# A change to a kernel

A Trainium2 kernel in raw Bass. Each change is traced through the code before it is run; then its result is given, and at the end why.

## The inputs

From the reference program:

~~~python
D_MODEL = 2048
BATCH = 1
SEQ = 256
DEPTH = 1
MIX_WIDTH = D_MODEL
RWKV_WIDTH = MIX_WIDTH // 2
RWKV_HEAD = 64
RWKV_HEADS = RWKV_WIDTH // RWKV_HEAD
DECAY_LORA = 64
AAA_LORA = 64
GATE_LORA = 160
RWKV_LN_EPS = 64e-5
ATT_WIDTH = MIX_WIDTH - RWKV_WIDTH
ATT_HEAD = 128
ATT_HEADS = ATT_WIDTH // ATT_HEAD
ATT_KV_HEADS = 2
IDX_HEADS = 16
IDX_HEAD = 64
TOPK_MAX = 256
Q_BLOCK = 128
ROPE_THETA = 500000.0
N_MEM = 256
CROSS_HEADS = 4
CROSS_HEAD = 128
D_FF = 4 * D_MODEL
NORM_EPS = 1e-5
RWKV_SPLITS = (RWKV_WIDTH, RWKV_WIDTH, RWKV_WIDTH, DECAY_LORA, AAA_LORA, GATE_LORA)
ATT_SPLITS = (ATT_WIDTH, ATT_KV_HEADS * ATT_HEAD, ATT_KV_HEADS * ATT_HEAD,
              IDX_HEADS * IDX_HEAD, IDX_HEAD, IDX_HEADS)
RWKV_COLS = sum(RWKV_SPLITS)
ATT_COLS = sum(ATT_SPLITS)
IN_COLS = RWKV_COLS + ATT_COLS
CHUNK = 64
N_META = 16
HEAD_DIM = 128
SB_HEADS = 8
FOX_HEADS = 8
SB_WIDTH = SB_HEADS * HEAD_DIM
FOX_WIDTH = FOX_HEADS * HEAD_DIM
MIX_WIDTH_2 = SB_WIDTH + FOX_WIDTH
def setup_inputs(seed=0):
    out = dict(first_inputs(seed))
    for name, value in second_inputs(seed + 1).items():
        if name != "x":
            out[name + "_2"] = value
    return out
def setup_inputs(seed=0):
    import zlib
    import numpy as np
    out = dict(_drawn_inputs(seed))
    spreads = {}
    factors = {'lnx_w': 3.428,
     'lnx_b': 3.432,
     'norm_cross': 7.908,
     'norm_mem': 5.568,
     'fox_q_gain_2': 5.643,
     'fox_k_gain_2': 6.148,
     'sb_out_gain_2': 8.11,
     'fox_out_gain_2': 13.262,
     'norm_ffn_2': 7.985}
    for name, (base, spread) in spreads.items():
        noise = np.random.default_rng([zlib.crc32(name.encode()), seed]).standard_normal(out[name].shape)
        drawn = base * np.exp(spread * noise) if base else spread * noise
        out[name] = jnp.asarray(drawn.astype(out[name].dtype))
    for name, factor in factors.items():
        out[name] = (out[name] * factor).astype(out[name].dtype)
    return out
~~~

## The kernel

This version passes the check below. Parts that the changes do not touch are left out, as marked.

~~~python
import numpy as np
import concourse.bass as bass
from concourse import mybir
from concourse.alu_op_type import AluOpType as ALU
from contextlib import ExitStack
FP32 = mybir.dt.float32
I32 = mybir.dt.int32
U32 = mybir.dt.uint32
FP32R = mybir.dt.float32r
ACT = mybir.ActivationFunctionType
AX = mybir.AxisListType.X
P = 128
D = 2048
SEQ = 256
TILES = SEQ // P
META = 16
CTX = META + SEQ
SLABS = D // P
FF = 4 * D
R_W, R_HEAD = 1024, 64
# ... lines 21 to 23 left out
A_W, A_HEAD, A_HEADS, A_KV = 1024, 128, 8, 2
I_HEADS, I_HEAD = 16, 64
# ... lines 26 to 32 left out
E_HEADS, E_TOP, N_KEYS = 8, 16, 128
# ... lines 34 to 43 left out
CHUNK = 512
SLOTS = 4
SLOT_SLABS = 2
PARTS = 4
AHEAD = 3
# ... lines 49 to 54 left out
class Product:
    def __init__(self, name, w, k, col0, widths, tok, per_body, lo=META, hi=CTX, row0=0, packed=False, near=False):
        self.name, self.w, self.k, self.col0, self.widths, self.tok = name, w, k, col0, widths, tok
        self.row0, self.slabs = row0, k // P
        self.per_body, self.bodies = per_body, len(widths) // per_body
        self.lo, self.hi, self.packed, self.near = lo, hi, packed, near
        self.tiles = k // (P * SLOT_SLABS)
        self.turns = self.tiles * per_body // SLOTS
# ... lines 63 to 68 left out
    def slab(self, i, c, n):
        return i * (self.per_body * self.slabs) + (self.slab0 + c * self.slabs + n)
# ... lines 71 to 73 left out
def lay_out(products):
    turn, slab, used = 0, 0, [0] * 8
# ... lines 76 to 80 left out
class Chain:
    def __init__(self, eng, sem):
        self.eng, self.sem, self.n = eng, sem, 0
    def __call__(self, ins):
        self.n += 1
        ins.then_inc(self.sem, 1)
        self.eng.wait_ge(self.sem, self.n)
        return self.n
def build(nc, A, out):
    with ExitStack() as ctx:
        sems = {}
        def sem(name):
            if name not in sems:
                sems[name] = ctx.enter_context(nc.semaphore(name))
            return sems[name]
        TOTAL = 53120
        X0 = 14816
        XN, RING = SLABS * CTX, SLOTS * SLOT_SLABS * CHUNK
# ... lines 99 to 104 stand in the diff
        for name, off, n in (("w_hi", RING, PARTS * CHUNK), ("w_lo", RING + PARTS * CHUNK, PARTS * CHUNK),
                             ("x_hi", X0, XN), ("x_lo", X0 + XN, XN),
                             ("hid_hi", BASE, FF * SEQ // 2 // P), ("hid_lo", BASE + FF * SEQ // 2 // P, FF * SEQ // 2 // P),
                             ("mem_hi", MEM_AT, TILES * D), ("mem_lo", MEM_AT + TILES * D, TILES * D),
                             ("logit_hi", LOGIT_AT, SLABS * HEADS2), ("logit_lo", LOGIT_AT + SLABS * HEADS2, SLABS * HEADS2), ("", TOTAL, 0)):
            if off > place:
                ctx.enter_context(nc.sbuf_tensor(f"space_{place}", [P, off - place], FP32))
            if n:
                parts[off] = ctx.enter_context(nc.sbuf_tensor(name, [P, n], FP32R))
# ... lines 114 to 117 left out
        def at(off, *shape):
            n = 1
            for s in shape:
                n *= s
            assert off + n <= TOTAL, (off, n)
            v = zone_all[:, off - BASE:off - BASE + n] if off >= BASE else lasting[:, off:off + n]
            assert off >= BASE or off + n <= BASE
            if len(shape) == 2:
                v = v.rearrange("p (a b) -> p a b", a=shape[0])
            if len(shape) == 3:
                v = v.rearrange("p (a b c) -> p a b c", a=shape[0], b=shape[1])
            return v
        def part_at(off, *shape):
            n = shape[0] * shape[1]
            return parts[off][:, 0:n].rearrange("p (a b) -> p a b", a=shape[0])
# ... lines 133 to 143 left out
        ident = take(P)
# ... lines 145 to 150 left out
        diag_at = top[0]
# ... lines 152 to 154 left out
        small = take(552)
# ... lines 156 to 158 left out
        base = top[0]
        assert base == BASE
        bank = lambda k: acc[:, k, :]
# ... lines 162 to 211 left out
        spots = [X0 + i * n4 for i in range(7)] + [x_rest + 3 * R_W + i * n4 for i in range(3)]
# ... lines 213 to 277 left out
        sq_k, sq_q = flat(merged)[:, 0:HEADS2 * CTX], flat(fgate)
        FOX_PIECES = [(flat(fkT)[:, a:min(a + CHUNK, HEADS2 * CTX)], sq_k[:, a:min(a + CHUNK, HEADS2 * CTX)], 1)
                      for a in range(0, HEADS2 * CTX, CHUNK)]
# ... lines 281 to 283 left out
        fox_root = spare[:, 0:4 * CHUNK].rearrange("p (k c) -> p k c", k=4)
        piece_bank = lambda i: (7, 4, 5, 6)[i % 4]
# ... lines 286 to 325 stand in the diff
            Product("in0", w("w_in"), D, 0, [CHUNK] * 2, True, 2),
            Product("cross_k", w("w_kv_cross"), D, 0, [CHUNK], False, 1, 0, SEQ),
# ... lines 328 to 344 left out
            Product("query", w("peer_w_query_2"), D, 0, [CHUNK] * 4, False, 4),
        ):
# ... lines 347 to 352 stand in the diff
        acc_free = [sem(f"acc_free{i}") for i in range(8)]
        def chunk_done(eng, g, c, i=0):
            eng.wait_ge(slab_used, g.slab(i, c, g.slabs - 1) + PARTS + 1)
# ... lines 356 to 410 left out
        def loop(eng, n, body, first=0):
            if n == first + 1:
                body(first)
            elif n > first:
                with eng.Fori(first, n) as i:
                    body(i)
# ... lines 417 to 424 left out
        s_yr0, s_lnx, s_yv, s_ysd, s_yr, s_out = (sem(n) for n in (
# ... lines 426 to 434 left out
        def places(first, second, n, ahead):
            a, b = G[first], G[second]
            if n < 2 * a.slabs + ahead:
                return first, divmod(n, a.slabs)
            return second, divmod(n - 2 * a.slabs, b.slabs)
        def hooks(first, second, calls, ahead=0):
            found = {first: {}, second: {}}
            for n, f in sorted(calls, key=lambda e: e[0]):
                name, key = places(first, second, n, ahead)
                before = found[name].get(key)
                found[name][key] = f if before is None else (lambda f=f, before=before: (before(), f()))
# ... lines 446 to 465 stand in the diff
        def _(sp):
            def load_params():
                chunk_done(sp, G["cross_v"], 0)
                sp.dma_start(w0, A["w_decay0"][0].partition_broadcast(P)).then_inc(s_par, 16)
                for n, name in enumerate(("a0", "k_k", "k_a")):
                    sp.dma_start(params[:, n], A[name][0].partition_broadcast(P)).then_inc(s_par, 16)
            def stream(g):
                rows = g.w.rearrange("(s p) n -> p s n", p=P)
                def body(i):
                    for c in range(g.per_body):
# ... lines 476 to 478 left out
                        for j in range(g.tiles):
                            slot = g.tile(i, c, j)[0]
                            if g.slab0 or c or j >= SLOTS:
                                sp.wait_ge(lo_ready, g.slab(i, c, SLOT_SLABS * (j + 1 - SLOTS)))
                            cols = bass.ds(i * (g.per_body * CHUNK) + g.col0 + c * CHUNK, width)
                            r0 = g.row0 // P + SLOT_SLABS * j
                            sp.dma_start(ring[:, slot, :, 0:width], rows[:, r0:r0 + SLOT_SLABS, cols]
                                         ).then_inc(tile_full[slot], 16)
                loop(sp, g.bodies, body)
            for t in range(TILES):
                sp.dma_start(h[:, t], A["x"][0, t * P:(t + 1) * P, :]).then_inc(s_x, 16)
            sp.wait_ge(s_rows0, 1)
            for row, rows, name in GAIN_ROWS:
                sp.dma_start(gain_rows[row:row + rows], A[name][0].rearrange("(s p) -> s p", p=P)).then_inc(s_gain, 16)
            sp.dma_start(gain_rows[BIAS_ROW:BIAS_ROW + 1, 0:HEADS2], A["b_forget_2"]).then_inc(s_gain, 16)
            for g in G.values():
                stream(g)
# ... lines 496 to 506 stand in the diff
            step = Chain(pool, s_pool)
            def keep(m, pattern, base, cm, cmp=ALU.is_ge, fill=0.0):
                return step(pool.affine_select(out=m, in_=m, pattern=pattern, base=base,
# ... lines 510 to 514 left out
            def rests(*names, after={}):
                for name in names:
                    g = G[name]
                    def body(i):
                        for c in range(g.per_body):
                            width = g.widths[c]
                            for s in range(g.slabs):
                                slot, k = g.tile(i, c, s // SLOT_SLABS)[0], s % PARTS
                                pool.wait_ge(hi_ready, g.slab(i, c, s) + 1)
                                pool.tensor_tensor(w_lo[:, k, 0:width], ring[:, slot, s % SLOT_SLABS, 0:width],
                                                   w_hi[:, k, 0:width].bitcast(FP32), ALU.subtract).then_inc(lo_ready, 1)
                                if (c, s) in after:
                                    after[c, s]()
                    loop(pool, g.bodies, body)
# ... lines 529 to 610 left out
            pool.wait_ge(lo_ready, G["mix"].slab(0, 0, 0))
            rests("mix", "cross_q", "cross_o", "up0", "down0", "up1", "down1")
            for k in range(8):
                pool.wait_ge(acc_free[k], G["fox_kv"].used0[k] + 1)
            pool.dma_start(w_logit, A["w_in_2"][0].rearrange("(s p) n -> p s n", p=P)[:, :, 7 * W2:C_IN]).then_inc(s_meta, 16)
            step(pool.memset(pick[0:HEADS2], 0.0))
            keep(pick[0:HEADS2], [[-1, HEADS2], [0, P]], 0, 1, ALU.not_equal, 1.0)
            pool.memset(ones, 1.0).then_inc(s_c2, 1)
            pool.wait_ge(s_meta, 16)
# ... lines 620 to 652 stand in the diff
            def norm_start(name, src, rows=P, xn=xn):
                act.activation(xn[0:rows, 0], src(0), ACT.Square, accum_out=ssum[0:rows, 0:1]).then_inc(s_ss, 1)
            def norm_finish(name, src, rows=P, xn=xn):
# ... lines 656 to 659 left out
                act.activation(xn[0:rows, 0], src(0), ACT.Copy, scale=var[0:rows, 0:1]).then_inc(s_xn, 1)
# ... lines 661 to 663 left out
            def hi(g, i, c, s, width=None):
                width = width or g.widths[min(c, len(g.widths) - 1)]
                slot, turn = g.tile(i, c, s // SLOT_SLABS)
# ... lines 667 to 670 left out
            def round_and_read(g, read=lambda i, c: None, before_last=None, between={}, rounded=AHEAD, at_first={}):
# ... lines 672 to 693 left out
                last_hooks, done = (between, AHEAD) if g.bodies > 1 else ({**at_first, **between}, rounded)
# ... lines 695 to 1027 left out
            def square_heads(t, kind):
                act.wait_ge(a_done, (M_FOX if kind else M_SB) + (t + 1) * HEADS2)
                junk = spare[:, t * W2:(t + 1) * W2] if kind else fgate[:, t]
                act.activation(junk, merged[:, t, kind * W2:(kind + 1) * W2], ACT.Square,
                               accum_out=ssum[:, t:t + 1]).then_inc(s_ss, 1)
# ... lines 1033 to 1035 left out
            def round_fox(c, t):
# ... lines 1037 to 1039 left out
                for j in range(4):
                    last = act.activation(foxT[0][:, 4 * c + j, t * P:(t + 1) * P], src[:, j], ACT.Copy,
                                          scale=gains[:, 5, 8 + 4 * c + j:8 + 4 * c + j + 1])
# ... lines 1043 to 1068 left out
            def read_subkeys():
                for k in range(4):
                    act.wait_ge(s_sk, k + 1)
                    act.activation(subkT[:, 4 * k:4 * k + 4], bank(4 + k).rearrange("p (j c) -> p j c", j=4), ACT.Copy).then_inc(s_skT, 1)
            round_and_read(G["out2_sb"], between={(2, 5): read_subkeys})
            first_hooks = quick_norm("ffn", G["query"], xn3, 6, xn3[:, 0, 0:CHUNK])
            def read_scores(c):
                act.wait_ge(s_sp, c + 1)
                b = 4 * (c % 2)
                act.activation(scores[:, :, c * CHUNK:(c + 1) * CHUNK], acc[:, b:b + TILES], ACT.Copy).then_inc(s_sc, 1)
            round_and_read(G["query"], reader_T("query", (pqT, pqT[:, 8:16]), SEQ),
                           between={(c + 1, 12): lambda c=c: read_scores(c) for c in range(3)}, rounded=4, at_first=first_hooks)
            read_scores(3)
            def exp_gates(hx):
# ... lines 1083 to 1104 stand in the diff
            TT, TS, STT, RED = dve.tensor_tensor, dve.tensor_scalar, dve.scalar_tensor_tensor, dve.tensor_reduce
            def norm_scale(name, eps, rows=P, width=D, src=None, xn=xn, normed=None):
                tiles = norm_tiles[name]
                if src:
                    dve.drain()
                    dve.tensor_tensor_reduce(out=xn[:, 1], in0=src(1), in1=src(1), scale=1.0, scalar=0.0, op0=ALU.mult,
                                             op1=ALU.add, accum_out=ssum[:, 1:2]).then_inc(s_ss, 1)
                dve.wait_ge(s_ss, sums0[name] + tiles)
                TS(var[0:rows, 0:tiles], ssum[0:rows, 0:tiles], 1.0 / width, eps, ALU.mult, ALU.add).then_inc(s_var, 1)
# ... lines 1114 to 1118 left out
            def rest_turned(name, dst, gain, rows=P, tiles=TILES, slabs=SLABS, off=META, slab0=0):
                for t in range(tiles):
                    for k in range(slabs // 4):
# ... lines 1122 to 1124 left out
                        cols = slice(off + t * P, off + t * P + rows)
                        hi, lo = (x[:, 4 * k:4 * k + 4, cols] for x in dst)
# ... lines 1127 to 1552 left out
            def gate_heads(c, t):
                cols = slice(c * CHUNK, (c + 1) * CHUNK)
# ... lines 1555 to 1558 left out
            def rest_fox(c, t):
                dve.wait_ge(s_xh, g0["fox"] + 2 * c + t + 1)
                src = fox_bank(c, t).rearrange("p (s c) -> p s c", s=4)
                hi, lo = (x[:, 4 * c:4 * c + 4, t * P:(t + 1) * P] for x in foxT)
# ... lines 1563 to 1566 left out
            def add_chunk(g, c):
                chunk_done(dve, g, c)
                for t in range(TILES):
                    k = 2 * (c % 2) + t
                    cols = h[:, t, c * CHUNK:(c + 1) * CHUNK]
# ... lines 1572 to 1596 left out
            dve.wait_ge(s_erow, 32)
            dve.wait_ge(s_xn, xn0["ffn"] + 4)
            dve.wait_ge(s_xd, xd0["ffn"] + 4)
            for t in range(TILES):
                TT(hb[:, t], xn3[:, t], gain_row, ALU.mult).then_inc(s_hb, 1)
            b1 = best1.bitcast(FP32)
            i1 = bestf.bitcast(U32)
            jn = picked[:, 0].bitcast(U32)
            hi, lo = picked[:, 1].bitcast(U32), picked[:, 2].bitcast(U32)
# ... lines 1606 to 1611 stand in the diff
                w = work1[:, 0:src.shape[-1]]
                step(dve.match_replace(w, val[:, 0:8], src, TAKEN))
                step(dve.max(val[:, 8:16], w))
                step(dve.max_index(idx[:, 8:16], val[:, 8:16], w))
            cw = lambda t: coef[:, t].rearrange("p (h k) -> p h k", h=E_HEADS)
            pair = best1.rearrange("p (h q) a -> p h q a", q=2)
            lists = bestf.rearrange("p (h q) a -> p h q a", q=2)
            def choose(t, c):
                hs, ks, js = slice(2 * c, 2 * c + 2), slice(4 * c, 4 * c + 4), slice(2 * c * E_TOP, 2 * (c + 1) * E_TOP)
                shape = [P, 2, E_TOP, E_TOP]
                rows = hot[:, js]
                cand = rows.rearrange("p (h a) b -> p h a b", h=2)
                flat = rows.rearrange("p a b -> p (a b)")
                for k in range(4 * c, 4 * c + 4):
                    best16(best1[:, k], i1[:, k], scores[:, t, k * N_KEYS:(k + 1) * N_KEYS])
                step(TT(cand, pair[:, hs, 0].unsqueeze(3).to_broadcast(shape), pair[:, hs, 1].unsqueeze(2).to_broadcast(shape), ALU.add))
                for e in range(2):
                    j = (2 * c + e) * E_TOP
                    best16(best2[:, t, 2 * c + e], jn[:, j:j + E_TOP], flat[:, e * 256:(e + 1) * 256])
                ins = TT(cw(t)[:, hs], best2[:, t, hs], best2[:, t, hs, 0:1].to_broadcast([P, 2, E_TOP]), ALU.subtract)
                if c % 2:
                    ins.then_inc(s_bs, 1)
                TS(hi[:, js], jn[:, js], 4, None, ALU.logical_shift_right)
                TS(lo[:, js], jn[:, js], 15, None, ALU.bitwise_and)
                step(dve.tensor_copy(bestf[:, ks], i1[:, ks]))
                step(dve.tensor_copy(picked[:, 1:3, js], picked[:, 1:3, js].bitcast(U32)))
                for q_ in range(2):
                    at_ = picked[:, 1 + q_, js].rearrange("p (h k) -> p h k", h=2).unsqueeze(3).to_broadcast(shape)
# ... lines 1640 to 1659 stand in the diff
                step(RED(esum[:, t, hs], cw(t)[:, hs], AX, ALU.add))
                step(dve.reciprocal(esum[:, t, hs], esum[:, t, hs]))
# ... lines 1662 to 1705 stand in the diff
                pe.sem_inc(acc_free[k], 1)
            pe.sem_inc(slab_used, PARTS)
# ... lines 1708 to 2164 left out
            def turn_fox(c, t):
# ... lines 2166 to 2172 left out
                for j in range(4):
                    first = W2 + (4 * c + j) * P
# ... lines 2175 to 2208 left out
            def key_scores(c):
                for k in range(4 * (c % 2), 4 * (c % 2) + 4):
                    pe.wait_ge(acc_free[k], g.used0[k] + c // 2 + 2)
                for t in range(TILES):
                    for j in range(4):
                        last = pe.matmul(bank(4 * (c % 2) + t)[:, j * P:(j + 1) * P], pqT[:, 4 * c + j, t * P:(t + 1) * P],
                                         subkT[:, 4 * c + j], start=True, stop=True)
                last.then_inc(s_sp, 1)
            before = {(c + 1, 8): lambda c=c: key_scores(c) for c in range(3)}
            for c in (2, 3):
                before[c, 0] = lambda c=c: pe.wait_ge(s_sc, c - 1)
            product(g, xT, before, first_hooks)
            key_scores(3)
# ... lines 2222 to 2239 stand in the diff
    nc = bacc.Bacc("TRN2", target_bir_lowering=False, num_devices=1)
    arrays, dram = {}, {}
# ... lines 2242 to 2249 left out
~~~

## The check

Each version is built for the chip and then run in the instruction-level simulator with its race detector on. The run must end, and the outputs must be finite and agree with the reference within bounds. A version can fail by a data race, a semaphore race, a deadlock, NaN or inf, wrong values, a read of memory that it has not written, or a refusal by the build. The simulator fills memory that was never written with NaN and refuses most reads of bytes that still belong to an earlier tile. The race detector takes semaphore waits and drains, with what follows from them, as order. Queue order serves between TensorE's matmuls and transposes, except in the row-tile case below; on another engine it does not order a compute instruction's write after an earlier compute instruction's read, whatever the distance. It also counts as data races, when nothing orders them, two engines on one PSUM bank and 32-partition quadrant, reads included; two matmuls from different row tiles of one tiling mode into one bank and quadrant; and two Pool instructions in which different Q7 cores both read or both write the same 16 partitions, the cores being counted from each operand's start partition. A wait on an engine's compute instruction covers its earlier compute instructions. Most reads of SBUF or PSUM bytes last written under another tensor's name are refused, padding included.

## Change 1, to the kernel above

~~~diff
--- before.py
+++ after.py
@@ -99,6 +99,8 @@
         BASE = X0 + 2 * XN
         MEM_AT = BASE + TILES * IN_COLS + 2 * C_HEADS * SEQ + TILES * D
         with nc.sbuf_tensor("lasting", [P, BASE], FP32) as lasting, nc.sbuf_tensor("zone", [P, TOTAL - BASE], FP32) as zone_all:
+            pass
+        with nc.sbuf_tensor("before_dense", [P, X0 + 1024], FP32), nc.sbuf_tensor("dense", [P, TILES * P * N_KEYS], FP32) as dense_all:
             pass
         LOGIT_AT = BASE + 26688
         parts, place = {}, 0
@@ -286,40 +288,71 @@
         fox_turned = parts[BASE + FF * SEQ // 2 // P]
         fox_bank = lambda c, t: bank(3 if (c, t) == (1, 1) else 7)
         foxT = tuple(fox_turned[:, n * 8 * SEQ:(n + 1) * 8 * SEQ].rearrange("p (s c) -> p s c", s=8) for n in range(2))
+        C_AT, HALF_D = X0 + 1024, D // 2
         z = base
-        hb = at(z, TILES, D); z += TILES * D
+        pqT = at(z, 2 * E_HEADS, SEQ); z += 2 * E_HEADS * SEQ
         gain_row = at(z, D); z += D
-        pqT = at(z, 2 * E_HEADS, SEQ); z += 2 * E_HEADS * SEQ
         subk = at(z, 2 * E_HEADS, P); z += 2 * E_HEADS * P
+        z = C_AT + TILES * P * N_KEYS // 2
         subkT = at(z, 2 * E_HEADS, P); z += 2 * E_HEADS * P
-        xn3 = at(z, TILES, D); z += TILES * D
-        scores = at(z, TILES, 2 * E_HEADS * N_KEYS); z += TILES * 2 * E_HEADS * N_KEYS
-        bufs_z = z
-        best1 = at(z, 2 * E_HEADS, E_TOP); z += 2 * E_HEADS * E_TOP
+        free_row_at = z
+        z = C_AT + TILES * P * N_KEYS - 2 * TILES * D - 3472
+        best1 = at(z, 2 * E_HEADS, E_TOP)
+        split_keys = at(z, 2 * TILES, P)
+        z += 2 * E_HEADS * E_TOP
         bestf = at(z, 2 * E_HEADS, E_TOP); z += 2 * E_HEADS * E_TOP
         work1 = at(z, 256); z += 256
         best2 = at(z, TILES, E_HEADS, E_TOP); z += TILES * E_HEADS * E_TOP
         hot = at(z, E_HEADS * E_TOP, E_TOP); z += E_HEADS * E_TOP * E_TOP
         picked = at(z, 3, E_HEADS * E_TOP); z += 3 * E_HEADS * E_TOP
         iota16 = at(z, E_TOP); z += E_TOP
-        experts = at(z, TILES, P).bitcast(U32); z += TILES * P
+        assert free_row_at + D <= z - 3472
+        scores_at = z
+        scores = at(z, TILES, 2 * E_HEADS * N_KEYS); z += TILES * 2 * E_HEADS * N_KEYS
+        hb_at = z
+        hb = at(z, TILES, D); z += TILES * D
+        assert z == C_AT + TILES * P * N_KEYS
+        half_rows_at = z
+        xn3 = at(z, TILES, D); z += TILES * D
         dots = at(z, TILES, P); z += TILES * P
-        coef = at(z, TILES, P); z += TILES * P
         esum = at(z, TILES, E_HEADS); z += TILES * E_HEADS
         assert z <= TOTAL, z
-        spots = [base + n * D for n in (2, 5, 7, 8)] + [z] + [n * D for n in range(4)] + [X0 + n * D for n in range(4)]
-        spots += [base + n * D for n in (3, 4, 6)]
-        assert z + D <= TOTAL
-        rows_buf = [at(spot, D) for spot in spots]
+        z = diag_at - 8 - 5 * P
+        experts = at(z, TILES, P).bitcast(U32); z += TILES * P
+        coef = at(z, TILES, P); z += TILES * P
+        key_no = at(z, P); z += P
+        z = diag_at
+        diag = at(z, 4, P); z += 4 * P
+        half_rows_no = at(z, TILES, P).bitcast(U32); z += TILES * P
+        coefT = at(z, TILES, P); z += TILES * P
+        assert z <= diag_at + 2 * TILES * CTX
+        keysT = small[:, 40:552].rearrange("p (k s) -> p k s", k=2 * TILES)
         junk = hot.rearrange("p a b -> p (a b)")
-        diag = at(diag_at, 4, 2, P)
-        PAIRS_OF_ROWS, HALF_ROWS = 8, P // 2
-        ROUNDS = HALF_ROWS // (2 * PAIRS_OF_ROWS)
-        EXPERT_PHASES = [(hx, table) for hx in range(2 * TILES) for table in ("peer_u_2", "peer_v_2")]
+        U_SPOTS = [base + 4096, base + 6144, half_rows_at, half_rows_at + D, free_row_at] + [n * D for n in range(4)]
+        U_SPOTS += [X0 + n * D for n in range(4)] + [C_AT + TILES * P * N_KEYS // 2, base, base + D]
+        U_SPOTS += [scores_at, scores_at + D, hb_at]
+        u_rows = [at(spot, D) for spot in U_SPOTS]
+        FIRST_TILE, SECOND_TILE = (5, 7, 8, 13, 4, 6, 0, 1, 9, 10, 11, 12, 14, 15), (5, 7, 8, 13, 4, 16, 17, 18)
+        U_SLOTS = TILES * P
+        U_BUF = [q if q < 16 else FIRST_TILE[(q - 16) % 14] if q < P else SECOND_TILE[(q - P) % 8] for q in range(U_SLOTS)]
+        U_SEM = [b if b < 16 else b - 7 for b in U_BUF]
+        U_USE = [U_SEM[:q].count(U_SEM[q]) for q in range(U_SLOTS)]
+        U_BEFORE = [max([k for k in range(q) if U_SEM[k] == U_SEM[q]], default=None) for q in range(U_SLOTS)]
+        half_rows = [at(half_rows_at + n * HALF_D, HALF_D) for n in range(4)]
+        V_EARLY = 96
+        V_AFTER = {80 + k: k for k in range(64)} | {150 + 2 * k: 64 + k for k in range(V_EARLY - 64)}
+        CHOOSE_AFTER = {40: (0, 2), 64: (0, 3), 88: (1, 0), 104: (1, 1), 118: (1, 2), 126: (1, 3)}
+        COEFS_AFTER = {66: 0, 129: 1, 220: 2, 255: 3}
+        HALF_ROWS = P // 2
         half_slice = lambda hx: slice(hx % 2 * HALF_ROWS, (hx % 2 + 1) * HALF_ROWS)
-        row_of = lambda hx, i, n, k: hx % 2 * HALF_ROWS + i * 2 * PAIRS_OF_ROWS + 2 * n + k
-        dots_round, sums_round = (lambda hx, i: 2 * hx * ROUNDS + i), (lambda hx, i: (2 * hx + 1) * ROUNDS + i)
-        BY_PE, BY_DVE = range(0, PAIRS_OF_ROWS, 2), range(1, PAIRS_OF_ROWS, 2)
+        dense = dense_all.rearrange("p (t i) -> p t i", i=N_KEYS)
+        GROUPS = TILES * P // 4
+        one_hot = at(D, 2, 2 * 4 * P)
+        hot_of = lambda g, k: one_hot[:, g % 2, k * 4 * P:(k + 1) * 4 * P].rearrange("p (n c) -> p n c", n=4)
+        v_raw = at(0, 4, HALF_D)
+        v_hi, v_lo = (part_at(RING + n * PARTS * CHUNK, 2, HALF_D) for n in range(2))
+        dense_now = parts[X0][:, 0:1024].rearrange("p (k s t) -> p k s t", k=2, s=2)
+        BY_DVE = 768
         G = {}
         w = lambda n: A[n][0]
         for g in (
@@ -347,6 +380,7 @@
             G[g.name] = g
         lay_out(list(G.values()))
         following = dict(zip(list(G)[:-1], list(G)[1:]))
+        TURNS = sum(g.turns * g.bodies for g in G.values())
         tile_full = [sem(f"tile_full{i}") for i in range(SLOTS)]
         hi_ready, lo_ready = sem("hi_ready"), sem("lo_ready")
         slab_used = sem("slab_used")
@@ -446,20 +480,26 @@
             return found[first], found[second]
         step_at = lambda k: 3 * k + 1
         s_ang, s_trig, s_rope, s_kturn, s_kT2 = (sem(n) for n in ("angle_ready", "sines_ready", "rotated", "keys_turned", "keyT_ready"))
-        s_qturn, s_qT2, s_ix, s_rel, s_acc2, s_sel = (sem(n) for n in (
-            "queries_turned", "queryT_ready", "index_product", "relu_ready", "index_added", "selected"))
+        s_qturn, s_qT2, s_ix, s_rel, s_acc2 = (sem(n) for n in (
+            "queries_turned", "queryT_ready", "index_product", "relu_ready", "index_added"))
         s_meta, s_c2, s_vt, s_vr, s_lg, s_lf0, s_lf1, s_lf2, s_ct, s_cc = (sem(n) for n in (
             "meta_loaded", "const2_ready", "values_turned", "values_read", "logits_done", "logits_biased", "logits_log",
             "cum_ready", "cum_turned", "cum_column"))
         s_lw = sem("logit_weights_split")
-        s_fs, s_fp, s_fr, s_fn, s_l, s_fg, s_mg, s_erow = (sem(n) for n in (
-            "fox_squares", "fox_sums", "fox_roots", "fox_normed", "stick_log", "gate2_exp", "merged_ready", "expert_rows_loaded"))
-        s_sk, s_skT, s_sp, s_sc, s_bs, s_be, s_ix0, s_dot, s_gelu, s_coef, s_hb = (sem(n) for n in (
+        s_fs, s_fp, s_fr, s_fn, s_l, s_mg, s_erow = (sem(n) for n in (
+            "fox_squares", "fox_sums", "fox_roots", "fox_normed", "stick_log", "merged_ready", "expert_rows_loaded"))
+        s_sk, s_skT, s_sp, s_sc, s_bs, s_be, s_ix0, s_dot, s_gelu, s_hb = (sem(n) for n in (
             "subkeys_turned", "subkeysT_ready", "key_scores_done", "key_scores_read", "best_shifted", "best_exp",
-            "experts_ready", "dots_ready", "gelu_done", "coef_ready", "hb_ready"))
+            "experts_ready", "dots_ready", "gelu_done", "hb_ready"))
         s_diag, s_coefs = sem("diagonals_ready"), sem("coefs_ready")
-        rows_full = [sem(f"rows_full{n}") for n in range(PAIRS_OF_ROWS)]
-        rows_used = [sem(f"rows_used{n}") for n in range(PAIRS_OF_ROWS)]
+        u_full = [sem(f"u_row_full{n}") for n in range(16)]
+        v_full = [sem(f"half_row_full{n}") for n in range(4)]
+        s_dotted, s_wpe, s_wdve = sem("u_row_dotted"), sem("half_row_weighed_pe"), sem("half_row_weighed_dve")
+        s_keys, s_keysT, s_keysR, s_coefT, s_coefR = (sem(n) for n in (
+            "keys_split", "key_columns_turned", "key_columns_ready", "coef_turned", "coef_columns_ready"))
+        s_hot, s_dense, s_denseR = sem("one_hots_ready"), sem("dense_product"), sem("dense_read")
+        s_vlo_dve = sem("v_low_ready_dve")
+        V_SLAB = G["query"].slab(0, 3, SLABS - 1) + 1
         s_hm, s_hid, s_fin, s_fgain = sem("meta_rows_loaded"), sem("hidden_ready"), sem("final_norm"), sem("final_gain_loaded")
         block = ctx.enter_context(nc.Block())
         @block.sync
@@ -496,11 +536,19 @@
                 if g.name == "in":
                     sp.wait_ge(s_gd, TILES)
                     sp.dma_start(bonus_row, A["r_k"][0].rearrange("h n -> (h n)").partition_broadcast(P)).then_inc(s_par, 16)
-            for t in range(TILES):
-                for c in range(4):
-                    cols = slice(c * CHUNK, (c + 1) * CHUNK)
-                    sp.wait_ge(s_hb, TILES + 4 * t + c + 1)
-                    sp.dma_start(out[0, t * P:(t + 1) * P, cols], h[:, t, cols]).then_inc(s_out, 16)
+            for i in range(N_KEYS):
+                if i == 0:
+                    sp.wait_ge(s_dot, 2 * TILES)
+                if i == 2:
+                    sp.wait_ge(s_dense, GROUPS)
+                if i >= 4:
+                    sp.wait_ge(s_vlo_dve, i - 3)
+                    sp.wait_ge(lo_ready, V_SLAB + i - 3)
+                sp.dma_start(v_raw[:, i % 4], A["peer_v_2"][0][i * P:(i + 1) * P, 0:HALF_D]).then_inc(tile_full[i % 4], 16)
+            for n, (t, c) in enumerate([(t, c) for half in (2, 0) for t in range(TILES) for c in (half, half + 1)]):
+                cols = slice(c * CHUNK, (c + 1) * CHUNK)
+                sp.wait_ge(s_hb, TILES + n + 1)
+                sp.dma_start(out[0, t * P:(t + 1) * P, cols], h[:, t, cols]).then_inc(s_out, 16)
             sp.wait_ge(s_out, 16 * 4 * TILES)
         @block.gpsimd
         def _(pool):
@@ -620,33 +668,53 @@
             step(pool.tensor_copy(logit_w[0], w_logit))
             TT(logit_w[1], w_logit, logit_w[0].bitcast(FP32), ALU.subtract).then_inc(s_lw, 1)
             rests("fox_kv", "fox_q", "sb_k", "sb_q", "sb_v", "fox_gate", "out2_fox", "out2_sb")
-            def gather(phase, i, n, k):
-                (hx, table), rnd = EXPERT_PHASES[phase], phase * ROUNDS + i
-                if n == 0 and k == 0 and i % 2 == 0:
-                    pool.wait_ge(s_ix0, 2 * hx + i // 2 + 1)
-                if k == 0 and rnd:
-                    pool.wait_ge(rows_used[n], rnd)
-                j = row_of(hx, i, n, k)
+            def gather_u(q):
+                t, j, b = q // P, q % P, U_BUF[q]
+                if j % 32 == 0:
+                    pool.wait_ge(s_ix0, q // 32 + 1)
+                if U_USE[q]:
+                    pool.wait_ge(s_dotted, U_BEFORE[q] + 1)
+                if b in (16, 17):
+                    pool.wait_ge(s_ix0, 4 * TILES)
+                elif b == 18:
+                    pool.wait_ge(s_dot, 2)
                 pool.indirect_dma_start(
-                    out=rows_buf[2 * n + k], out_offset=None, in_=A[table][0],
-                    in_offset=bass.IndirectOffsetOnAxis(ap=experts[:, hx // 2, j:j + 1], axis=0)
-                ).then_inc(rows_full[n], 16)
-            early = [(0, 0), (0, 1), (1, 0), (1, 1), (2, 0)]
-            rests("query", after={at_: lambda n=n, k=k: gather(0, 0, n, k) for at_, (n, k) in zip(((2, 15), (3, 2), (3, 5), (3, 8), (3, 11)), early)})
+                    out=u_rows[b], out_offset=None, in_=A["peer_u_2"][0],
+                    in_offset=bass.IndirectOffsetOnAxis(ap=experts[:, t, j:j + 1], axis=0)
+                ).then_inc(u_full[U_SEM[q]], 16)
+            v_halves = A["peer_v_2"][0].rearrange("e (c d) -> (e c) d", c=2)
+            def gather_v(q):
+                t, j, b = q // P, q % P, q % 4
+                if q >= V_EARLY + 4:
+                    pool.wait_ge(s_wdve, q - 4 - V_EARLY + 1)
+                elif q >= 4:
+                    pool.wait_ge(s_wpe, q - 4 + 1)
+                else:
+                    pool.wait_ge(s_dotted, 4)
+                pool.indirect_dma_start(
+                    out=half_rows[b], out_offset=None, in_=v_halves,
+                    in_offset=bass.IndirectOffsetOnAxis(ap=half_rows_no[:, t, j:j + 1], axis=0)
+                ).then_inc(v_full[b], 16)
+            early = ((2, 15), (3, 2), (3, 5), (3, 8), (3, 11))
+            rests("query", after={at_: lambda q=q: gather_u(q) for q, at_ in enumerate(early)})
             pool.wait_ge(lo_ready, G["query"].slab(0, 3, SLABS - 1) + 1)
-            gather(0, 0, 2, 1)
-            gather(0, 0, 3, 0)
+            gather_u(5)
+            gather_u(6)
             chunk_done(pool, G["query"], 3)
-            gather(0, 0, 3, 1)
-            for phase in range(len(EXPERT_PHASES)):
-                for i in range(ROUNDS):
-                    for n in range(PAIRS_OF_ROWS):
-                        if phase == 0 and i == 0 and n < 4:
-                            continue
-                        if phase == 0 and i == 0 and n == 6:
-                            pool.wait_ge(s_sp, 4)
-                        for k in range(2):
-                            gather(phase, i, n, k)
+            for q in range(7, U_SLOTS):
+                if q == 13:
+                    pool.wait_ge(s_sp, 4)
+                gather_u(q)
+                if q in V_AFTER:
+                    gather_v(V_AFTER[q])
+            done = V_EARLY
+            for i in range(N_KEYS):
+                while done < min(U_SLOTS, V_EARLY + 4 + (i * (U_SLOTS - V_EARLY - 4)) // (N_KEYS - 4)):
+                    gather_v(done)
+                    done += 1
+                pool.wait_ge(hi_ready, V_SLAB + i + 1)
+                pool.tensor_tensor(v_lo[:, i % 2, BY_DVE:], v_raw[:, i % 4, BY_DVE:], v_hi[:, i % 2, BY_DVE:].bitcast(FP32),
+                                   ALU.subtract).then_inc(lo_ready, 1)
         @block.scalar
         def _(act):
             step = Chain(act, s_act)
@@ -1083,22 +1151,69 @@
                 act.wait_ge(s_bs, hx + 1)
                 part = coef[:, hx // 2, half_slice(hx)]
                 act.activation(part, part, ACT.Exp).then_inc(s_be, 1)
-            exp_gates(0)
-            for hx in range(2 * TILES):
+            def gelu_dots(hx):
                 act.wait_ge(s_dot, hx + 1)
                 part = dots[:, hx // 2, half_slice(hx)]
                 act.activation(part, part, ACT.Gelu).then_inc(s_gelu, 1)
-                act.wait_ge(s_coefs, hx + 1)
-                for i in range(ROUNDS):
-                    for n in BY_PE:
-                        if i:
-                            act.wait_ge(rows_used[n], sums_round(hx, i))
-                        for k in range(2):
-                            slot = row_of(hx, i, n, k)
-                            last = act.activation(diag[:, n // 2, k], ident, ACT.Copy, scale=coef[:, hx // 2, slot:slot + 1])
-                        last.then_inc(s_diag, 1)
-                    if i == 2 and hx + 1 < 2 * TILES:
-                        exp_gates(hx + 1)
+            def diagonal(q):
+                if q >= 4:
+                    act.wait_ge(s_wpe, q - 4 + 1)
+                act.activation(diag[:, q % 4], ident, ACT.Copy, scale=coef[:, 0, q:q + 1]).then_inc(s_diag, 1)
+            def one_hots(g):
+                if g >= 2:
+                    act.wait_ge(s_dense, g - 1)
+                for n in range(4):
+                    s_ = 4 * g + n
+                    for k in range(2):
+                        last = act.activation(hot_of(g, k)[:, n], key_no, ACT.Abs, scale=-1.0, bias=keysT[:, k, s_:s_ + 1])
+                step(last)
+                step(act.activation(one_hot[:, g % 2], one_hot[:, g % 2], ACT.Relu, scale=-1.0, bias=1.0))
+                for n in range(4):
+                    s_ = 4 * g + n
+                    last = act.activation(hot_of(g, 1)[:, n], hot_of(g, 1)[:, n], ACT.Copy, scale=coefT[:, 0, s_:s_ + 1])
+                last.then_inc(s_hot, 1)
+            def read_dense(g):
+                act.wait_ge(s_dense, g + 1)
+                act.activation(dense[:, 4 * g:4 * g + 4], bank(6 + g % 2).rearrange("p (n c) -> p n c", n=4), ACT.Copy).then_inc(s_denseR, 1)
+            def read_coefs(t):
+                act.wait_ge(s_coefT, t + 1)
+                act.activation(coefT[:, t], bank(7)[:, 0:P], ACT.Copy).then_inc(s_coefR, 1)
+                act.wait_ge(s_coefR, t + 1)
+            exp_gates(0)
+            gelu_dots(0)
+            exp_gates(1)
+            act.wait_ge(s_coefs, 1)
+            for q in range(48):
+                diagonal(q)
+            exp_gates(2)
+            exp_gates(3)
+            gelu_dots(1)
+            for q in range(48, 64):
+                diagonal(q)
+            act.wait_ge(s_keysT, 1)
+            act.activation(keysT.rearrange("p k s -> p (k s)"), bank(6), ACT.Copy).then_inc(s_keysR, 1)
+            act.wait_ge(s_coefs, 2)
+            act.wait_ge(s_keysR, 1)
+            read_coefs(0)
+            for g in range(GROUPS // TILES):
+                one_hots(g)
+                if g:
+                    read_dense(g - 1)
+                if 64 + g < V_EARLY:
+                    diagonal(64 + g)
+            read_dense(GROUPS // TILES - 1)
+            gelu_dots(2)
+            gelu_dots(3)
+            read_coefs(1)
+            for g in range(GROUPS // TILES, GROUPS):
+                read_dense(g)
+            act.wait_ge(s_denseR, GROUPS)
+            for i in range(N_KEYS):
+                act.wait_ge(tile_full[i % 4], 16 * (TURNS + i // 4 + 1))
+                if i >= 2:
+                    act.wait_ge(slab_used, PARTS + V_SLAB + i - 1)
+                act.activation(v_hi[:, i % 2], v_raw[:, i % 4], ACT.Copy)
+                act.activation(dense_now[:, 0, i % 2], dense[:, :, i], ACT.Copy).then_inc(hi_ready, 1)
         @block.vector
         def _(dve):
             step = Chain(dve, s_vec)
@@ -1606,6 +1721,8 @@
             step(dve.memset(iota16[:, 0:1], 0.0))
             for k in range(1, E_TOP):
                 step(dve.memset(iota16[:, k:k + 1], float(k)))
+            step(dve.memset(work1[:, 0:P], 1.0))
+            step(dve.tensor_tensor_scan(key_no, work1[:, 0:P], work1[:, 0:P], -1.0, ALU.add, ALU.bypass))
             def best16(val, idx, src):
                 step(dve.max(val[:, 0:8], src))
                 step(dve.max_index(idx[:, 0:8], val[:, 0:8], src))
@@ -1640,20 +1757,22 @@
                     step(TT(cand, at_, iota16.unsqueeze(1).unsqueeze(1).to_broadcast(shape), ALU.is_equal))
                     step(TT(cand, cand, lists[:, hs, q_].unsqueeze(2).to_broadcast(shape), ALU.mult))
                     step(RED(picked[:, 1 + q_, js], rows, AX, ALU.add))
+                step(TS(picked[:, 0, js], picked[:, 2, js], 2.0, 1.0, ALU.mult, ALU.add))
+                STT(half_rows_no[:, t, js], picked[:, 1, js], 2.0 * N_KEYS, picked[:, 0, js], ALU.mult, ALU.add)
                 STT(experts[:, t, js], picked[:, 1, js], float(N_KEYS), picked[:, 2, js], ALU.mult, ALU.add).then_inc(s_ix0, 1)
                 dve.wait_ge(s_ix0, 4 * t + c + 1)
-            def dot_products(hx):
-                t = hx // 2
-                for i in range(ROUNDS):
-                    for n in range(PAIRS_OF_ROWS):
-                        dve.wait_ge(rows_full[n], (dots_round(hx, i) + 1) * 32)
-                        for k in range(2):
-                            slot = row_of(hx, i, n, k)
-                            last = dve.tensor_tensor_reduce(out=junk, in0=rows_buf[2 * n + k], in1=hb[:, t], scale=1.0, scalar=0.0,
-                                                            op0=ALU.mult, op1=ALU.add, accum_out=dots[:, t, slot:slot + 1])
-                            if k == 1:
-                                last.then_inc(rows_used[n], 1)
-                            dve.drain()
+            def split_experts():
+                for t in range(TILES):
+                    TS(hi, experts[:, t], 7, None, ALU.logical_shift_right)
+                    step(TS(lo, experts[:, t], N_KEYS - 1, None, ALU.bitwise_and))
+                    step(dve.tensor_copy(split_keys[:, 2 * t:2 * t + 2], picked[:, 1:3].bitcast(U32)))
+                dve.nop().then_inc(s_keys, 1)
+            def dot_product(q):
+                t, j, b = q // P, q % P, U_BUF[q]
+                dve.wait_ge(u_full[U_SEM[q]], 16 * (U_USE[q] + 1))
+                dve.tensor_tensor_reduce(out=junk, in0=u_rows[b], in1=hb[:, t], scale=1.0, scalar=0.0,
+                                         op0=ALU.mult, op1=ALU.add, accum_out=dots[:, t, j:j + 1]).then_inc(s_dotted, 1)
+                dve.drain()
             def gates(hx):
                 t, hs = hx // 2, slice(4 * (hx % 2), 4 * (hx % 2) + 4)
                 dve.wait_ge(s_be, hx + 1)
@@ -1662,44 +1781,64 @@
                 step(TT(cw(t)[:, hs], cw(t)[:, hs], esum[:, t, hs].unsqueeze(2).to_broadcast([P, 4, E_TOP]), ALU.mult))
             def coefs(hx):
                 t, part = hx // 2, half_slice(hx)
-                dve.nop().then_inc(s_dot, 1)
                 gates(hx)
                 dve.wait_ge(s_gelu, hx + 1)
                 step(TT(coef[:, t, part], coef[:, t, part], dots[:, t, part], ALU.mult))
                 dve.nop().then_inc(s_coefs, 1)
-            def weigh_rows(hx, i):
-                t = hx // 2
-                for n in BY_DVE:
-                    dve.wait_ge(rows_full[n], (sums_round(hx, i) + 1) * 32)
-                    for k in range(2):
-                        slot = row_of(hx, i, n, k)
-                        last = STT(h[:, t], rows_buf[2 * n + k], coef[:, t, slot:slot + 1], h[:, t], ALU.mult, ALU.add)
-                        if k == 1:
-                            last.then_inc(rows_used[n], 1)
-                        dve.drain()
-            def add_sums(t):
-                for n in BY_PE:
-                    dve.wait_ge(rows_used[n], sums_round(2 * t + 1, ROUNDS - 1) + 1)
-                for c in range(4):
-                    cols = h[:, t, c * CHUNK:(c + 1) * CHUNK]
-                    TT(cols, bank(4 * t + c), cols, ALU.add).then_inc(s_hb, 1)
+            def one_hots(g):
+                dve.wait_ge(s_dense, g - 1)
+                for n in range(4):
+                    s_ = 4 * (g - GROUPS // TILES) + n
+                    TS(hot_of(g, 0)[:, n], key_no, keysT[:, 2, s_:s_ + 1], None, ALU.is_equal)
+                    last = TS(hot_of(g, 1)[:, n], key_no, keysT[:, 3, s_:s_ + 1], coefT[:, 1, s_:s_ + 1], ALU.is_equal, ALU.mult)
+                last.then_inc(s_hot, 1)
+            def weigh_half_row(q):
+                t, j, b = q // P, q % P, q % 4
+                dve.wait_ge(v_full[b], 16 * (q // 4 + 1))
+                STT(h[:, t, HALF_D:], half_rows[b], coef[:, t, j:j + 1], h[:, t, HALF_D:], ALU.mult, ALU.add).then_inc(s_wdve, 1)
+                dve.drain()
+            def add_bank(t, c, b):
+                cols = h[:, t, c * CHUNK:(c + 1) * CHUNK]
+                TT(cols, bank(b), cols, ALU.add).then_inc(s_hb, 1)
             for c in range(2):
                 dve.wait_ge(s_sc, c + 1)
                 choose(0, c)
             dve.wait_ge(lo_ready, G["query"].slab(0, 3, SLABS - 1) + 1)
-            for hx in range(2 * TILES):
-                dot_products(hx)
-                coefs(hx)
-                for i in range(ROUNDS):
-                    weigh_rows(hx, i)
-                    if i < 2 and hx + 1 < 2 * TILES:
-                        t, c = (hx + 1) // 2, (hx + 1) % 2 * 2 + i
-                        if t == 0:
-                            dve.wait_ge(s_sc, c + 1)
-                        choose(t, c)
-                    if i == 2 and hx == 2:
-                        add_sums(0)
-            add_sums(1)
+            for q in range(U_SLOTS):
+                dot_product(q)
+                if q % HALF_ROWS == HALF_ROWS - 1:
+                    dve.nop().then_inc(s_dot, 1)
+                if q in CHOOSE_AFTER:
+                    t, c = CHOOSE_AFTER[q]
+                    if t == 0:
+                        dve.wait_ge(s_sc, c + 1)
+                    choose(t, c)
+                    if (t, c) == (1, 3):
+                        split_experts()
+                if q in COEFS_AFTER:
+                    coefs(COEFS_AFTER[q])
+            dve.wait_ge(s_keysR, 1)
+            dve.wait_ge(s_coefR, 2)
+            for g in range(GROUPS // TILES, GROUPS):
+                one_hots(g)
+            done = V_EARLY
+            for i in range(N_KEYS):
+                dve.wait_ge(hi_ready, V_SLAB + i + 1)
+                TT(v_lo[:, i % 2, 0:BY_DVE], v_raw[:, i % 4, 0:BY_DVE], v_hi[:, i % 2, 0:BY_DVE].bitcast(FP32), ALU.subtract)
+                TT(dense_now[:, 1, i % 2], dense[:, :, i], dense_now[:, 0, i % 2].bitcast(FP32), ALU.subtract).then_inc(s_vlo_dve, 1)
+                while done < V_EARLY + ((i + 1) * (U_SLOTS - V_EARLY)) // N_KEYS:
+                    weigh_half_row(done)
+                    done += 1
+            dve.wait_ge(s_diag, V_EARLY)
+            dve.wait_ge(s_wpe, V_EARLY)
+            for c in range(2):
+                add_bank(0, 2 + c, 4 + c)
+            for c in range(2):
+                dve.nop().then_inc(s_hb, 1)
+            dve.wait_ge(slab_used, PARTS + V_SLAB + N_KEYS)
+            for t in range(TILES):
+                for c in range(2):
+                    add_bank(t, c, 2 * t + c)
         @block.tensor
         def _(pe):
             for k in range(8):
@@ -2222,18 +2361,52 @@
             for k in range(8):
                 pe.wait_ge(acc_free[k], G["query"].used0[k] + G["query"].uses(k) + 1)
             pe.wait_ge(s_sc, 4)
-            for hx in range(2 * TILES):
-                t = hx // 2
-                for i in range(ROUNDS):
-                    for n in BY_PE:
-                        pe.wait_ge(s_diag, (hx * ROUNDS + i) * len(BY_PE) + n // 2 + 1)
-                        pe.wait_ge(rows_full[n], (sums_round(hx, i) + 1) * 32)
-                        for k in range(2):
-                            for c in range(4):
-                                last = pe.matmul(bank(4 * t + c), diag[:, n // 2, k], rows_buf[2 * n + k][:, c * CHUNK:(c + 1) * CHUNK],
-                                                 start=hx % 2 == 0 and i == 0 and n == 0 and k == 0,
-                                                 stop=hx % 2 == 1 and i == ROUNDS - 1 and n == 6 and k == 1)
-                        last.then_inc(rows_used[n], 1)
+            def weigh_half_row(q):
+                pe.wait_ge(s_diag, q + 1)
+                pe.wait_ge(v_full[q % 4], 16 * (q // 4 + 1))
+                for c in range(2):
+                    last = pe.matmul(bank(4 + c), diag[:, q % 4], half_rows[q % 4][:, c * CHUNK:(c + 1) * CHUNK],
+                                     start=q == 0, stop=q == V_EARLY - 1)
+                last.then_inc(s_wpe, 1)
+            def turn_coefs(t):
+                pe.wait_ge(s_coefs, 2 * t + 2)
+                if t:
+                    pe.wait_ge(s_denseR, GROUPS // TILES)
+                pe.transpose(bank(7)[:, 0:P], coef[:, t], ident).then_inc(s_coefT, 1)
+            def dense_group(g):
+                pe.wait_ge(s_hot, g + 1)
+                if g >= 2:
+                    pe.wait_ge(s_denseR, g - 1)
+                for n in range(4):
+                    last = pe.matmul(bank(6 + g % 2)[:, n * P:(n + 1) * P], hot_of(g, 1)[:, n], hot_of(g, 0)[:, n], start=True, stop=True)
+                last.then_inc(s_dense, 1)
+            for q in range(64):
+                weigh_half_row(q)
+            pe.wait_ge(s_keys, 1)
+            for k in range(2 * TILES):
+                last = pe.transpose(bank(6)[:, k * P:(k + 1) * P], split_keys[:, k], ident)
+            last.then_inc(s_keysT, 1)
+            turn_coefs(0)
+            for g in range(GROUPS // TILES):
+                dense_group(g)
+                if 64 + g < V_EARLY:
+                    weigh_half_row(64 + g)
+            turn_coefs(1)
+            for g in range(GROUPS // TILES, GROUPS):
+                dense_group(g)
+            def v_tiles(i, first=False, final=False):
+                for k in range(2):
+                    pe.wait_ge(s_vlo_dve, i * 2 + k + 1)
+                    pe.wait_ge(lo_ready, V_SLAB + i * 2 + k + 1)
+                    for n, (cp, vp) in enumerate(((0, v_hi), (1, v_hi), (0, v_lo))):
+                        for t in range(TILES):
+                            for c in range(2):
+                                last = pe.matmul(bank(2 * t + c), dense_now[:, cp, k, t * P:(t + 1) * P], vp[:, k, c * CHUNK:(c + 1) * CHUNK],
+                                                 start=first and k == 0 and n == 0, stop=final and k == 1 and n == 2)
+                    last.then_inc(slab_used, 1)
+            v_tiles(0, first=True)
+            loop(pe, N_KEYS // 2 - 1, v_tiles, 1)
+            v_tiles(N_KEYS // 2 - 1, final=True)
 def kernel(**inputs):
     import concourse.bacc as bacc
     from concourse.bass_utils import run_bass_kernel_spmd
~~~

### Trace

1. Hunks in order.
   - Allocation: tensor `dense`, [P, 32768], at word X0+1024.
   - Layout: `pqT`, `subk`, `subkT`, scratch, `scores`, `hb`, `xn3` move; `experts`, `coef`, `key_no`, `coefT`, `half_rows_no` lie near `diag_at`; `keysT` in `small`; 19 u-row spots; `one_hot`, `v_raw`, `v_hi`, `v_lo`, `dense_now`.
   - `TURNS`; new semaphores.
   - SP: 128 v tiles, reordered output.
   - Pool: `gather_u`, `gather_v`, low parts.
   - ACT: diagonals, one-hots, dense reads, high parts.
   - DVE: `key_no`, `half_rows_no`, `split_experts`, dots, weighing, `add_bank`.
   - PE: banks 4/5 half rows, 6/7 transposes and dense groups, 0–3 v tiles.

2. Addresses in words. XN = 16·272 = 4352, so BASE = 14816+8704 = 23520 and C_AT = 15840. `pqT` 23520–27616, `gain_row` to 29664, `subk` to 31712. `subkT` 32224–34272, free row to 36320. Scratch begins at 48608−8192−3472 = 36944 and takes 256·4+2048+384+16 = 3472, ending 40416. `scores` to 44512, `hb` to 48608, the asserted end. `xn3` to 52704, `dots` 52960, `esum` 52976, under 53120. At `diag_at`: 512+256+256 = 1024, under 1088.

3. Does `subkT` (32224) destroy `foxT` (31712–35808)? `read_subkeys` runs inside `out2_sb`, and waits `s_sk` from PE transposes. `rests` lists out2_fox before out2_sb; a wait on PE covers its earlier matmuls, so this closes if PE follows that order. The load of `subk`, and the former contents of 640 words below `diag_at`, lie in left-out lines; nothing is concluded there.

4. u rows. Buffers 0–15 take q<16; afterwards `FIRST_TILE` cycles 14, `SECOND_TILE` cycles 8. Spots 2 and 3 are used only by q=2,3, and `gather_v(0)` waits `s_dotted, 4`. Spots 16/17 are `scores`; they wait `s_ix0` 8, after the last choose (after q=126). Spot 18 is `hb[:,0]`; it waits `s_dot` 2. Semaphores 9–11 are shared by spots 9–11 and 16–18, but `U_BEFORE` is by semaphore, so each increment is consumed first. Spot 13 holds `subkT`, guarded by `s_sp` 4 at q=13.

5. Can dense writes hit live rows? Tokens 0–127 fill 15840–32224, over spots 0, 1, 9–12, 14, 15. ACT waits `s_coefs` 2, given after q=129, beyond the first tile's dots. Tokens 128–255 fill 32224–48608 over spots 13, 4, scratch, `scores`, `hb`; ACT has passed `gelu_dots(3)`, hence `s_dot` 4, given after a drain. `one_hot` (2048–4096) is spot 6, absent from `SECOND_TILE`. All reads of `dense` follow writes under that same name.

6. Deadlock at the first half. ACT: `exp_gates(0)`, `gelu_dots(0)` (q=63), `exp_gates(1)` (choose (0,3) after q=64), then `s_coefs` 1 (q=66). Diagonals 0–47 need `gather_v` up to 47, issued after u 127. `gelu_dots(1)` follows, so DVE's `coefs(1)` at q=129 is released. Of `s_wpe`, Pool at u=128 needs only 45. That moves.

7. Second half. `gather_v(95)` is at u = 150+62 = 212. DVE stops at q=220 for `s_gelu` 3, which ACT gives after diagonal 95, needing rows gathered by then. `s_dot` 3 came at q=191. At q=255 the `s_dot` increment precedes `coefs(3)`. No cycle.

8. PSUM. Bank 6 holds the key columns; `dense_group(0)` waits `s_hot` 1, issued by ACT after `s_keysR`. Bank 7's coefficients are read before any one-hot. `turn_coefs(1)` waits `s_denseR` 32; group 33 waits `s_hot` 34, behind DVE's `s_coefR` 2. Group g waits `s_denseR` g−1, the read of g−2. Banks 0–3 were read under `s_sc` 4.

9. Can `s_hot` mix increments? ACT makes 1–32; DVE starts after `s_coefR` 2, which ACT gives after them. Ordered.

10. Values. `split_keys` holds id>>7 and id&127; after transposition, slots are partitions. The product gives out[low, high] = sum of coef, and `dense[:, :, i]` times v rows 128i..128i+127 matches. The scan starts at −1, adding 1: 0..127. Half-row number is 2·id+1, columns 1024 onward; the dense path supplies columns 0–1023. PE half rows q<96 all belong to tile 0, so adding banks 4/5 to tile 0 only is right.

11. v stream. i=0 waits `s_dot` 4; i=2 waits `s_dense` 64 because slots 2 and 3 cover `one_hot`. At i=4, `s_vlo_dve` 1 and `lo_ready` V_SLAB+1 free slot 0. ACT at i=2 waits `slab_used` PARTS+V_SLAB+1, tile 0's last matmul; that also covers DVE and Pool readers. The last, i=127, waits for 126 tiles. PE starts each bank once.

12. Interleave there: Pool at i=124 gathers up to q=255, needing `s_wdve` 156; DVE through iteration 124 weighs floor(1.25·125) = 156, and iteration 124 needs only tile 122's low parts. i=0: Pool has rows 96–99, DVE weighs 96. No hang.

13. Operands: both scalars of the DVE one-hot are fp32; GpSimd touches only SBUF; one PSUM input in `add_bank`.

14. The tail: two `add_bank` TTs increment `s_hb`, then two bare `dve.nop().then_inc(s_hb, 1)` with no drain between. The Trainium skill's PSUM page says a sequencer nop's increment can fire while an earlier instruction is in flight. Could SP's `s_hb` TILES+1 be met by a nop? Other nops here follow a drain or `step`; this one does not. Against that, the check's statement that a wait on an engine's compute instruction covers its earlier compute instructions would order it, if the nop counts as such an instruction. It stays the weakest place.

15. Weighing: buffers, banks and counts close. The riskiest new access is the dense write over u rows, closed by `act.wait_ge(s_coefs, 2)` and `s_dot` 4. The open risk is the bare nop on `s_hb`, a possible semaphore race, followed by moved buffers in unseen lines. Forecast: it will probably pass.

Verdict before the run: it passes the check (chance of passing: 64 in 100).

### Result

The version failed with a semaphore race.

~~~text
SemaphoreRace: SP (I-1862) waits for semaphore $217 hb_ready >= 3, which can be met by DVE (I-16914) (incremented it to 3) and also by DVE (I-16916) (incremented it to 5): on hardware the wait may pass after either.
~~~

## Trying a fix

Step 14 found this fault: the bare `dve.nop().then_inc(s_hb, 1)`. SP (I-1862) waits for `hb_ready` >= 3, meant for DVE I-16914, but I-16916, counted as 5, is not ordered after it. A repair must order each increment after the previous ones.

~~~diff
--- before.py
+++ after.py
@@ -1835,5 +1835,7 @@
                 add_bank(0, 2 + c, 4 + c)
             for c in range(2):
+                dve.wait_ge(s_hb, TILES + 2 + c)
                 dve.nop().then_inc(s_hb, 1)
+            dve.wait_ge(s_hb, TILES + 4)
             dve.wait_ge(slab_used, PARTS + V_SLAB + N_KEYS)
             for t in range(TILES):
~~~

Two increments for `hb` and two from `add_bank` make 4, so the first nop waits for TILES + 2 and the second for 5; the later adds start at 6. All these counts come from earlier DVE work, so no deadlock arises. Each weighed row is already drained before its half of `h` is published. The remaining risk is a second fault hidden behind this one, in the moved buffers or the stream of v tiles. Chance of passing: 77 in 100.

The patched version passed the check.

The run confirms that the waits on `s_hb` remove the reported race and that no second fault lay behind it in the check; the patched version was not run on a chip. The patch cures the fault: `TILES + 2` is reached only by both adds. It keeps the reordered output. The try's sentence that a repair must order each increment after the previous ones is too strict: an increment that a wait did not count is also safe when it is ordered after that wait. The waits for 5 and for `TILES + 4` may be more order than needed; no run tested the patch without either.

## Why change 1 failed

The deciding rule is on the Trainium skill's PSUM page: a nop runs on the sequencer, which waits only for earlier instructions to be dispatched, so its increment is no completion signal. Before the change, every increment in the tail came from an `add_sums` add itself, with no nop among them.

By that rule a chip could be harmed too: SP could store `h[:, 0, 1024:1536]` before the add has landed. That was not run on a chip.

The trace in hindsight. Step 14 reached the right line and asked the right question, then let the fault go: "a wait on an engine's compute instruction covers its earlier compute instructions would order it, if the nop counts as such an instruction". The PSUM page it had just cited puts the nop in a separate, sequencer-only class. The quoted statement also concerns a wait that has been met by a given instruction, while here the value 3 can be met by either of two. The two adds with no drain, the two nops and the wait for `TILES + n + 1` were all printed. Step 15 then ranked it as a possible risk under a pass.

Step 6 overstates one need: diagonal 47 waits for `s_wpe` 44, so for half rows up to 43, not 47. Its conclusion stands.

To carry over. When a bare nop pads a semaphore count after compute instructions that increment the same semaphore, check that a drain, or a wait that covers those instructions, stands before the nop, or that the nop is ordered after the wait that counts them; with none of these its increment can stand in for theirs at a wait whose value can be met by either.
